# A change to a kernel

A Trainium2 kernel in raw Bass. Each change is traced through the code before it is run; then its result is given, and at the end why.

## The inputs

From the reference program:

~~~python
D_MODEL = 1024
BATCH = 1
SEQ = 256
DEPTH = 2
N_MIXERS = 2
D_FF = 4 * D_MODEL
NORM_EPS = 1e-6
GLA_HEADS = 4
GLA_DK = D_MODEL // 2 // GLA_HEADS
GLA_DV = D_MODEL // GLA_HEADS
GLA_GATE_RANK = 16
GLA_TAU = 16.0
GLA_CHUNK = 64
GLA_IN = 2 * GLA_HEADS * GLA_DK + 2 * D_MODEL + GLA_GATE_RANK
DIFF_HEADS = 8
DIFF_DH = D_MODEL // DIFF_HEADS // 2
DIFF_DV = 2 * DIFF_DH
DIFF_IN = 3 * D_MODEL
ROPE_THETA = 500000.0
ROPE_DIM = DIFF_DH // 4
Q_BLOCK = 128
N_GLA = (DEPTH + 1) // 2
N_DIFF = DEPTH // 2
EPS = 1e-6
BLOCK = 128
RET_HEADS = D_MODEL // 256
RET_DK = 256
RET_DV = 2 * RET_DK
RET_QK = RET_HEADS * RET_DK
RET_V = RET_HEADS * RET_DV
RET_IN = 2 * RET_QK + 2 * RET_V
ROPE_BASE = 10000.0
SB_HEADS = D_MODEL // 64
SB_DH = 64
SB_IN = 3 * SB_HEADS * SB_DH
D_FF_2 = 2816
CONV_W = 3
_drawn_inputs = setup_inputs
def setup_inputs(seed=0):
    out = dict(first_inputs(seed))
    for name, value in second_inputs(seed + 1).items():
        if name != "x":
            out[name + "_2"] = value
    return out
def setup_inputs(seed=0):
    import zlib
    import numpy as np
    out = dict(_drawn_inputs(seed))
    spreads = {}
    factors = {'gla_b_a': 3.28,
     'gla_b_r': 8.0,
     'gla_norm_g': 3.488,
     'diff_subln_g': 3.161,
     'sb_norm_2': 5.107,
     'ffn_norm_2': 3.095,
     'ffn_conv_b_2': 3.135,
     'final_norm_2': 2.82}
    for name, (base, spread) in spreads.items():
        noise = np.random.default_rng([zlib.crc32(name.encode()), seed]).standard_normal(out[name].shape)
        drawn = base * np.exp(spread * noise) if base else spread * noise
        out[name] = __import__('jax').numpy.asarray(drawn.astype(out[name].dtype))
    for name, factor in factors.items():
        out[name] = (out[name] * factor).astype(out[name].dtype)
    return out
~~~

## The kernel

This version passes the check below. Parts that the changes do not touch are left out, as marked.

~~~python
import math
import numpy as np
import concourse.bass as bass
from concourse import mybir
from contextlib import ExitStack
P = 128
T = 256
TT = T // P
D = 1024
KT = D // P
DEPTH = 2
F_MLP = 4 * D
EPS = 1e-6
GH_, GDK, GDV, GCH = 4, 128, 256, 64
GRANK, GTAU = 16, 16.0
DH_, DDH, DDV = 8, 64, 128
ROPE_DIM, ROPE_THETA = 16, 500000.0
# ... lines 18 to 22 left out
NSLOT = 4
CHUNK = 2048
LAMBDA_INIT = 0.8 - 0.6 * math.exp(-0.3)
NEG = -2.0 ** 100
ROUND = 1.5 * 2.0 ** 23
# ... lines 28 to 34 stand in the diff
C_DQ = C_M0 + 2 * UNITS
C_DK, C_DV, C_DO = C_DQ + 4, C_DQ + 8, C_DQ + 12
C_M1 = C_DQ + 16
C_RQ = C_M1 + 2 * UNITS
C_RK, C_RV, C_RG, C_RO = C_RQ + 4, C_RQ + 8, C_RQ + 16, C_RQ + 24
C_F0 = C_RQ + 32
C_SQ = C_F0 + 3 * GROUPS
# ... lines 42 to 44 left out
SH_T, SC_T, SH_C, SC_C, GA_T, GA_C = range(6)
PART_OF = [0, 1, 3, 4, 2, 5]
ROW_GATES = (GA_T, 6 + GA_T, 6 + GA_C)
ADA_PARTS = 6 * DEPTH
ADA_STEPS = ADA_PARTS * KT
ADA_RING = 4
COL_C = 0
COL_ADAB = COL_C + KT
# ... lines 53 to 58 left out
NCOL = COL_CONV + 2 * 2 * FT * (CONV + 1)
# ... lines 60 to 62 left out
S_CAUS = S_SCAN + T
# ... lines 64 to 66 left out
S_INVF = S_NO + P
S_ONE = S_INVF + ROPE_DIM // 2
S_HALF = S_ONE + 1
NSHP = S_HALF + 8
# ... lines 71 to 78 left out
def build(nc, x_d, pos_d, stream_d, ada_d, cols_d, shp_d, retc_d, wa_d, wa2_d, br_d, gng_d, lam_d, sub_d,
# ... lines 80 to 85 left out
    with ctx:
# ... lines 87 to 97 left out
        acc = sb("acc", [P, D])
        ada_offset = nc.sbuf_base
        ada = sb("ada", [P, ADA_RING, D])
        cols = sb("cols", [P, NCOL])
        shp = sb("shp", [P, NSHP])
        mod = sb("mod", [P, ADA_PARTS * KT])
# ... lines 104 to 148 left out
        hid_hi = at("hid_hi", 7168, [2, 2, T], f32r)
        hid_lo = at("hid_lo", 8192, [2, 2, T], f32r)
# ... lines 151 to 185 left out
        ps = ctx.enter_context(nc.psum_tensor("ps", [P, 8, 512], f32))
# ... lines 187 to 193 left out
        ada_more = [sem(f"ada_more{i}") for i in range(ADA_RING)]
        ada_half = sem("ada_half")
        ada_step = sem("ada_step")
        ada_pe = sem("ada_pe")
        srow_done = sem("srow_done")
        ada_mm = sem("ada_mm")
        mod_done = sem("mod_done")
# ... lines 201 to 217 left out
        fc_tr = sem("fc_tr")
        hh_done = sem("hh_done")
        hl_done = sem("hl_done")
# ... lines 221 to 253 left out
        relu_done = sem("relu_done")
        sqh_done = sem("sqh_done")
        hid_done = sem("hid_done")
# ... lines 257 to 264 left out
        dtr_act = sem("dtr_act")
# ... lines 266 to 297 left out
        sq_done = sem("sq_done")
        rqk_done = sem("rqk_done")
        block = ctx.enter_context(nc.Block())
        (TR_N0, TR_GO, TR_N1, TR_N2, TR_DO, TR_N3, TR_N4, TR_RA, TR_RB, TR_N5, TR_N6, TR_N7) = range(12)
# ... lines 302 to 317 left out
        def split_of(stage, t, b):
            return HL_BASE[stage] + 4 * t + b + 1
# ... lines 320 to 323 left out
        def early_slot(s):
            r = s - ADA_RING
            if 0 <= r < 2 * NSLOT:
                return raw[:, r // 2, (r % 2) * D:(r % 2 + 1) * D], early_in[r], 16
            return ada[:, s % ADA_RING, :], ada_in[s % ADA_RING], 16 if s < ADA_RING else 32
        def slot_visit(c):
            return c if isinstance(c, tuple) else (c % NSLOT, c // NSLOT)
# ... lines 331 to 340 stand in the diff
            return (4, 6, 2)[p % 3]
        def bcast(ap, n):
# ... lines 343 to 345 left out
        def _(sp):
            sp.dma_start(cols[:, :], cols_d).then_inc(cols_in, 16)
            for s in range(2 * KT):
                part, k = s % 2, s // 2
                if s >= ADA_RING + 2 * NSLOT:
                    if part:
                        sp.wait_ge(ada_pe, (s - 2 * NSLOT - ADA_RING) // 2 + 1)
                    else:
                        sp.wait_ge(ada_step, s - 2 * NSLOT - ADA_RING + 2)
                if s == 2:
                    sp.dma_start(x[:, :, :], x_d).then_inc(x_in, 16)
                if s == 3:
                    sp.dma_start(shp[:, :], shp_d).then_inc(shp_in, 16)
                first = (part * KT + k) * P
                place, landed, _ = early_slot(s)
                sp.dma_start(place, ada_d[first:first + P, :]).then_inc(landed, 16)
            for c in range(NSLOT):
                sp.wait_ge(ada_step, ADA_RING + 2 * c + 2)
                sp.wait_ge(ada_pe, ADA_RING // 2 + c + 1)
                sp.dma_start(raw[:, c, :], stream_d[c * P:(c + 1) * P, :]).then_inc(raw_in[c], 16)
            with sp.Fori(1, NCHUNK // NSLOT) as i:
                for s in range(NSLOT):
                    sp.wait_ge(lo_done[s], i)
                    sp.dma_start(raw[:, s, :], stream_d[bass.ds((i * NSLOT + s) * P, P), :]).then_inc(raw_in[s], 16)
# ... lines 370 to 378 left out
        def _(pool):
# ... lines 380 to 394 left out
            def ada_load(s):
                pool.wait_ge(ada_step, s - ADA_RING + 1)
                pool.dma_start(ada[:, s % ADA_RING, :], ada_d[s * P:(s + 1) * P, :]).then_inc(ada_more[s % ADA_RING], 16)
# ... lines 398 to 402 left out
            pool.wait_ge(hl_done, 4)
            pool.memset(g_q[:, :, :, :, :], 0.0).then_inc(qzero, 1)
            for s in range(2 * KT + ADA_RING, 5 * KT):
                ada_load(s)
            pool.wait_ge(*y_read(Y_GR, 3))
            gate_bias(0)
            for h in range(GH_):
# ... lines 410 to 423 stand in the diff
                inverse_rms(stat[:, 1, 2 * h:2 * h + 2], stat[:, 0, 2 * h:2 * h + 2], 2, DDV).then_inc(drs, 1)
            for s in range(10 * KT + 6 + ADA_RING, 11 * KT + ADA_RING):
                ada_load(s)
            norm(3)
            gate_bias(2)
            for s in range(11 * KT + ADA_RING, ADA_STEPS):
                ada_load(s)
            pool.wait_ge(ada_step, ADA_STEPS)
            pool.dma_start(retc[:, :], retc_d).then_inc(retc_in, 16)
            pool.wait_ge(ada_mm, ADA_PARTS)
            pool.dma_start(acc[:, :], fg_d).then_inc(fg_in, 16)
            for t in range(TT):
                pool.wait_ge(mean_done, TT * 4 + t + 1)
                pool.tensor_tensor(rstd[:, 4 + 2 * t:6 + 2 * t], ssq[:, 10 + 2 * t:12 + 2 * t],
                                   shp[:, S_HALF:S_HALF + 2], ALU.pow).then_inc(rstd_done, 1)
            pool.dma_start(acc[:, :], fn_d).then_inc(fn_in, 16)
# ... lines 440 to 445 left out
        def _(act):
            ac = Count(act_chain)
            def hi(c):
                if not isinstance(c, tuple) and c >= NCHUNK:
                    return
                s, v = slot_visit(c)
                act.wait_ge(raw_in[s], v * 16 + 16)
                if isinstance(c, tuple) or v:
                    act.wait_ge(used[s], v)
                act.activation(w_hi[:, s, :], raw[:, s, :], ACT.Copy).then_inc(hi_done[s], 1)
            def square(x_count, n, dst=sq_out):
# ... lines 457 to 459 left out
                part = slice(half * 512, (half + 1) * 512)
                act.activation(dst[:, t, part], x[:, t, part], ACT.Square, scale=D ** -0.5,
                               accum_out=ssq[:, 2 * half + t:2 * half + t + 1]).then_inc(ssq_done, 1)
            def square_scaled(n):
                t, half = n // 2, n % 2
                act.wait_ge(xf_done, n + 1)
                part = slice(half * 512, (half + 1) * 512)
                act.activation(sq_fg[t][:, half, :], xn[:, t, part], ACT.Square, scale=D ** -0.5,
                               accum_out=ssq[:, 6 + 2 * half + t:7 + 2 * half + t]).then_inc(ssq_done, 1)
            def norm_tile(stage, t, scale_col, bias_col):
                for b in range(4):
                    if b % 2 == 0:
                        act.wait_ge(tr_done, 4 * stage + 2 * t + b // 2 + 1)
                    for kt in (2 * b, 2 * b + 1):
                        src = ps[:, 4 + 2 * t + kt // 4, (kt % 4) * P:(kt % 4 + 1) * P]
                        last = act.activation(h32[:, kt, t * P:(t + 1) * P], src, ACT.Identity,
                                              bias=bias_col(kt) if bias_col else 0.0, scale=scale_col(kt))
                    last.then_inc(hh_done, 1)
            def evacuate(i, n, landed, func):
                t, which = n // 2, n % 2
                act.wait_ge(*landed)
# ... lines 481 to 546 left out
            act.activation(maskr[:, P:4 * P], shp[:, S_CAUS:S_CAUS + 3 * P], ACT.Copy).then_inc(mask_done, 1)
# ... lines 548 to 558 left out
            act.activation(g_t[:, :, :], g_t[:, :, :], ACT.Ln, bias=shp[:, S_ONE:S_ONE + 1]).then_inc(ln_done, 1)
# ... lines 560 to 588 left out
            hi(C_M0)
            hi(C_M0 + 1)
            act.wait_ge(gsc_done, 2)
            boundary(1, X_GLA, TR_N1, lambda kt: gsc[:, KT + kt:KT + kt + 1],
# ... lines 593 to 626 stand in the diff
                     lambda kt: mod[:, (6 + SH_T) * KT + kt:(6 + SH_T) * KT + kt + 1], C_DQ)
            def d_features(dst, n):
                for b in range(4):
                    act.wait_ge(dtr, n + b + 1)
                    act.activation(dst[:, 2 * b:2 * b + 2, :].rearrange("p k t -> p (k t)"), ps[:, 4 + b, :],
                                   ACT.Copy).then_inc(dtr_act, 1)
            for c in range(C_DQ, C_DQ + 3):
# ... lines 634 to 780 left out
        def _(dve):
# ... lines 782 to 785 left out
            def lo(c):
                if not isinstance(c, tuple) and c >= NCHUNK:
                    return
                s, v = slot_visit(c)
                dve.wait_ge(hi_done[s], v + 1)
                dve.tensor_tensor(w_lo[:, s, :], raw[:, s, :], w_hi[:, s, :].bitcast(f32), ALU.subtract)\
                    .then_inc(lo_done[s], 1)
            def add_step(s, k, place, landed, fill, inc=1):
                dve.wait_ge(landed, fill)
                for half, done in ((slice(0, 512), ada_half), (slice(512, D), ada_step)):
                    rows, ck = place[:, half], csil[:, k:k + 1]
                    if k == 0:
                        dve.tensor_scalar(acc[:, half], rows, ck, None, ALU.mult).then_inc(done, inc)
                    else:
                        dve.wait_ge(done, s)
                        dve.scalar_tensor_tensor(acc[:, half], rows, ck, acc[:, half], ALU.mult, ALU.add)\
                            .then_inc(done, inc)
            def steps(first, n):
                for s in range(first, first + n):
                    if s % KT == 0:
                        dve.wait_ge(ada_mm, s // KT)
                    add_step(s, s % KT, ada[:, s % ADA_RING, :], ada_more[s % ADA_RING], 16 * ((s - 2 * KT) // ADA_RING + 1))
            def finish_part(p, bank):
                dve.wait_ge(ada_mm, p + 1)
                dve.tensor_tensor(mod[:, p * KT:(p + 1) * KT], ps[:, bank, 0:KT],
                                  cols[:, COL_ADAB + p * KT:COL_ADAB + (p + 1) * KT], ALU.add).then_inc(mod_done, 1)
# ... lines 812 to 827 left out
            def norm_split(stage):
                for b in range(4):
                    pair = slice(2 * b, 2 * b + 2)
                    dve.wait_ge(hh_done, 4 * stage + b + 1)
                    if b < 3:
                        link(dve.tensor_copy(h_hi[:, pair, :], h32[:, pair, :]))
                    dve.tensor_tensor(h_lo[:, pair, :], h32[:, pair, :], h_hi[:, pair, :].bitcast(f32), ALU.subtract)\
                        .then_inc(hl_done, 1)
            def split_tile(stage, t, first, n):
                for b in range(first, first + n):
                    part = slice(2 * b, 2 * b + 2), slice(t * P, (t + 1) * P)
                    dve.wait_ge(hh_done, split_of(stage, t, b))
                    link(dve.tensor_copy(h_hi[:, *part], h32[:, *part]))
                    dve.tensor_tensor(h_lo[:, *part], h32[:, *part], h_hi[:, *part].bitcast(f32), ALU.subtract)\
                        .then_inc(hl_done, 1)
            def split_stage(stage, dst, src_hi):
                for b in range(4):
                    dve.wait_ge(hh_done, HL_BASE[stage] + b + 1)
                    dve.tensor_tensor(dst[:, 2 * b:2 * b + 2, :].rearrange("p k t -> p (k t)"), ps[:, 4 + b, :],
                                      src_hi[:, 2 * b:2 * b + 2, :].rearrange("p k t -> p (k t)").bitcast(f32),
                                      ALU.subtract).then_inc(hl_done, 1)
            def make_diag(p):
                dve.wait_ge(mod_done, p + 1)
                for kt in range(KT):
                    last = dve.tensor_scalar(diag[:, kt, :], ident, mod[:, p * KT + kt:p * KT + kt + 1], None, ALU.mult)
                last.then_inc(diag_done, 1)
            def row_gate(n):
                dve.wait_ge(ada_mm, ROW_GATES[n] + 1)
                dve.wait_ge(gate_in, 16 * (n + 1))
                for j in range(2):
                    half = slice(j * 512, (j + 1) * 512)
                    last = dve.tensor_tensor(row[:, half], row[:, half], ps[:, 6 + j, :], ALU.subtract)
                last.then_inc(mod_done, 1)
# ... lines 861 to 867 left out
            def add_plain(y, b):
                dve.wait_ge(*y_written(y, b))
                half = slice((b % 2) * 512, (b % 2 + 1) * 512)
                dve.tensor_tensor(x[:, b // 2, half], x[:, b // 2, half], ps[:, b, :], ALU.add).then_inc(x_done, 1)
            def boundary(add, y, k, stage, c0):
                add(y, 0)
                add(y, 1)
                norm_mean(k, 0)
                scale_tile(k, 0)
                add(y, 2)
                split_tile(stage, 0, 0, 3)
                add(y, 3)
# ... lines 880 to 887 stand in the diff
            def angles():
                dve.wait_ge(small_in, 16 * 7)
                link(dve.tensor_copy(stat[:, 0, 0:TT], posi[:, :]))
                for t in range(TT):
                    last = dve.tensor_scalar(ang[:, 0, t, :], shp[:, S_INVF:S_INVF + 8], stat[:, 0, t:t + 1], None,
# ... lines 893 to 922 left out
            dve.tensor_reduce(lamc[:, 0:2], lamp[:, :, :], AX, ALU.add).then_inc(lam_sum, 1)
# ... lines 924 to 994 left out
            for b in range(2):
                dve.wait_ge(sc_mm, b + 1)
                dve.tensor_tensor(g_sm[:, 2 * b:2 * b + 2, :, :].rearrange("p h t k -> p (h t) k"),
                                  ps[:, 4 + b, :].rearrange("p (a k) -> p a k", a=4),
                                  bcast(shp[:, S_GLAM:S_GLAM + P], 4), ALU.mult).then_inc(sm_done, 1)
            def state(h):
# ... lines 1001 to 1008 left out
                dve.scalar_tensor_tensor(st[:, 2, :], st[:, 1, :], el[:, 4 * h + 2:4 * h + 3], kv[2],
                                         ALU.mult, ALU.add).then_inc(st_done, 1)
# ... lines 1011 to 1013 left out
            for b in range(4):
                dve.wait_ge(*y_written(Y_GR, b))
                half = slice((b % 2) * 512, (b % 2 + 1) * 512)
                dve.tensor_tensor(g_r[:, b // 2, half], ps[:, b, :], row[:, half], ALU.add).then_inc(y_dve, 1)
# ... lines 1018 to 1034 left out
            steps(4 * KT + 4, 4)
            lo(C_GO + 4)
            norm_scale(1, SC_C)
            lo(C_GO + 5)
# ... lines 1039 to 1095 stand in the diff
            def rotate(q, done):
                v = q[:, :, :].rearrange("p t (g k) -> p t g k", k=DDH)
                x1, x2 = v[:, :, :, 0:8], v[:, :, :, 8:16]
# ... lines 1099 to 1107 left out
                each(ALU.mult, r[1], a2, sin)
                each(ALU.mult, r[2], a2, cos)
                link(each(ALU.mult, r[3], a1, sin))
# ... lines 1111 to 1140 stand in the diff
                m = d_st[:, r, 0, :].rearrange("p (i t) -> p i t", i=2)
                dve.tensor_reduce(m[:, :, 1], ps[:, b:b + 2, 0:2 * P], AX, ALU.max, negate=True)
                dve.tensor_reduce(m[:, :, 0], ps[:, b:b + 2, 2 * P:3 * P], AX, ALU.max, negate=True).then_inc(ds_max, 1)
            def d_combine(h):
                r, par = h % 3, h % 2
# ... lines 1146 to 1187 left out
            steps(10 * KT + 6, 2)
            lo(C_DO + 4)
            norm_scale(3, 6 + SC_C)
            lo(C_DO + 5)
# ... lines 1192 to 1198 stand in the diff
                t, half = b // 2, slice((b % 2) * 512, (b % 2 + 1) * 512)
                dve.wait_ge(x_done, X_M1 - 3 + b)
                dve.tensor_tensor(xn[:, t, half], x[:, t, half], acc[:, half], ALU.mult).then_inc(xf_done, 1)
            def both_means(t):
                dve.wait_ge(ssq_done, ssq_before(4) + 4 * t + 4)
                link(dve.scalar_tensor_tensor(ssq[:, 10 + 2 * t:11 + 2 * t], ssq[:, t:t + 1], EPS, ssq[:, 2 + t:3 + t],
                                              ALU.add, ALU.add))
                link(dve.scalar_tensor_tensor(ssq[:, 11 + 2 * t:12 + 2 * t], ssq[:, 10 + 2 * t:11 + 2 * t], EPS,
                                              ssq[:, 6 + t:7 + t], ALU.mult, ALU.add))
                dve.tensor_tensor(ssq[:, 11 + 2 * t:12 + 2 * t], ssq[:, 11 + 2 * t:12 + 2 * t], ssq[:, 8 + t:9 + t],
                                  ALU.add).then_inc(mean_done, 1)
# ... lines 1210 to 1229 left out
            for n in range(2 * RH_):
                dst, h = (r_q, n) if n < RH_ else (r_k, n - RH_)
                dve.wait_ge(*((fc_tr, 2 * 2 + n + 1) if n < 2 else multiplied(C_RQ + n)))
# ... lines 1233 to 1271 left out
            def ffn(layer, c0):
                def earlier_taps(g, value):
                    G = GROUPS * layer + g
                    dve.wait_ge(cv_act if value else cg_act, G + 1)
# ... lines 1276 to 1283 left out
                    last.then_inc(cv_dve if value else cg_dve, 1)
                c = c0 + 4
                for g in range(GROUPS):
                    G = GROUPS * layer + g
                    par = g % 2
                    earlier_taps(g, 0)
                    lo(c)
                    earlier_taps(g, 1)
# ... lines 1292 to 1297 stand in the diff
                    lo(c + 1)
                    c += 2
                    if 0 < g < GROUPS - 1:
# ... lines 1301 to 1306 left out
            def s_soft(p):
# ... lines 1308 to 1310 left out
                dve.scalar_tensor_tensor(s_b[:, p % 3, 1, :, :], ps[:, s_bank(p):s_bank(p) + 2, 0:3 * P], 0.0,
                                         s_b[:, p % 3, 0, :, :], ALU.max, ALU.add).then_inc(spm, 1)
# ... lines 1313 to 1338 left out
        def _(pe):
            def chunk_ready(c):
                s, v = slot_visit(c)
                pe.wait_ge(hi_done[s], v + 1)
                pe.wait_ge(lo_done[s], v + 1)
                return s
            def rows(c, lhs_hi, lhs_lo, start, stop, bank_free=None):
                s = chunk_ready(c)
                def step(k, t, n, p):
                    first = start and k == 0 and p == 0
                    if first and bank_free:
                        pe.wait_ge(*bank_free(2 * t + n))
                    lhs = (lhs_hi, lhs_hi, lhs_lo)[p](k, t)
                    w = (w_hi, w_lo, w_hi)[p][:, s, k * D + n * 512:k * D + (n + 1) * 512]
                    return pe.matmul(ps[:, 2 * t + n, :], lhs, w, start=first, stop=stop and k == 1 and p == 2)
                if stop:
                    for t in range(TT):
                        for n in range(2):
                            for k in range(2):
                                for p in range(3):
                                    last = step(k, t, n, p)
                            if 2 * t + n < 3:
                                last.then_inc(y_part, 1)
                else:
                    for k in range(2):
                        for t in range(TT):
                            for p in range(3):
                                for n in range(2):
                                    last = step(k, t, n, p)
                last.then_inc(used[s], 1)
            def last_two(a, b, lhs, ready, between):
                slots = chunk_ready(a), chunk_ready(b)
                for t in range(TT):
                    for n in range(2):
                        for second, s in enumerate(slots):
                            if t == n == 0 and second:
                                pe.wait_ge(*ready)
                            for k in range(2):
                                high, low = lhs(second, k, t)
                                for p in range(3):
                                    w = (w_hi, w_lo, w_hi)[p][:, s, k * D + n * 512:k * D + (n + 1) * 512]
                                    last = pe.matmul(ps[:, 2 * t + n, :], (high, high, low)[p], w, start=False,
                                                     stop=second == k == 1 and p == 2)
                            if t == n == 1 and not second:
                                last.then_inc(used[s], 1)
                                between()
                        if 2 * t + n < 3:
                            last.then_inc(y_part, 1)
                last.then_inc(used[slots[1]], 1)
            def norm_tile(k, t):
                pe.wait_ge(nd_done, TT * k + t + 1)
                for kt in range(KT):
                    last = pe.transpose(ps[:, 4 + 2 * t + kt // 4, (kt % 4) * P:(kt % 4 + 1) * P],
                                        xn[:, t, kt * P:(kt + 1) * P], ident)
                    if kt % 4 == 3:
                        last.then_inc(tr_done, 1)
            def first_two(c0, k, stage, i):
                slots = chunk_ready(c0), chunk_ready(c0 + 1)
                for t in range(TT):
                    for second, s in enumerate(slots):
                        for kt in range(KT):
                            if not second and kt % 2 == 0:
                                pe.wait_ge(hl_done, split_of(stage, t, kt // 2))
# ... lines 1402 to 1408 left out
                            if second and t == 1 and kt == 1:
                                turn(i, 0)
                        last.then_inc(used[s] if t else fc_mm, 1)
            def turn(i, which):
                pe.wait_ge(fc_done, 4 * i + 3 + which)
                for f in range(2):
                    for t in range(TT):
                        last = pe.transpose(ps[:, 4 + which, f * T + t * P:f * T + (t + 1) * P],
# ... lines 1417 to 1436 stand in the diff
                def lhs(second, k, t):
                    kt = 2 * (i0 + second) + k
                    return hb[:, kt, t * P:(t + 1) * P], lb[:, kt, t * P:(t + 1) * P]
                return lhs
            def h_rows(c, i, n, bank_free=None, hb=h_hi, lb=h_lo, fresh=None):
                kt = 2 * (i % 4)
                if fresh is not None:
# ... lines 1444 to 1452 stand in the diff
                        wh, wl = w_hi[:, s, first:first + P], w_lo[:, s, first:first + P]
                        pe.matmul(out, wh, h_hi[:, kt, :], start=kt == 0, stop=False)
                        pe.matmul(out, wh, h_lo[:, kt, :], start=False, stop=False)
                        last = pe.matmul(out, wl, h_hi[:, kt, :], start=False, stop=kt == KT - 1)
                last.then_inc(used[s], 1)
            def transposes(stage, src, ready):
                for b in range(4):
                    pe.wait_ge(*ready(b))
                    if stage == TR_RB:
                        pe.wait_ge(hl_done, HL_BASE[TR_RA] + b + 1)
# ... lines 1463 to 1477 left out
            def sum_part(p, bank):
                pe.wait_ge(ada_step, max(p + 1, 2) * KT)
                if p:
                    pe.wait_ge(mod_done, p)
                for j in range(KT):
                    last = pe.matmul(ps[:, bank, j:j + 1], acc[:, j * P:(j + 1) * P], shp[:, S_ONE:S_ONE + 1],
                                     start=True, stop=True)
                last.then_inc(ada_mm, 1)
            def gate():
# ... lines 1487 to 1491 left out
            def row_gate(n):
                pe.wait_ge(ada_step, (ROW_GATES[n] + 1) * KT)
                for j in range(2):
                    last = pe.matmul(ps[:, 6 + j, :], shp[:, S_NO:S_NO + P], acc[:, j * 512:(j + 1) * 512],
                                     start=True, stop=True)
                last.then_inc(ada_mm, 1)
            pe.wait_ge(csil_done, 1)
            for k in range(KT):
                place, landed, fill = early_slot(2 * k + 1)
                pe.wait_ge(landed, fill)
# ... lines 1502 to 1552 left out
            pe.wait_ge(mod_done, 4)
# ... lines 1554 to 1560 left out
            def chunk_states(h):
# ... lines 1562 to 1568 left out
                for c, out in enumerate((ps[:, b, 0:GDV], ps[:, b + 1, 0:GDV], ps[:, b, GDV:2 * GDV])):
                    part = slice((c % 2) * GCH, (c % 2 + 1) * GCH)
# ... lines 1571 to 1591 left out
            h_rows(C_GO, 0, 4, fresh=TR_GO)
            h_rows(C_GO + 1, 1, 4, fresh=TR_GO)
            pe.wait_ge(hl_done, HL_BASE[TR_GO + 1])
# ... lines 1595 to 1641 stand in the diff
                        pe.wait_ge(dtr_act, b + 1)
                    for j in range(2):
                        for t in range(TT):
                            kt = 2 * b + j
                            last = pe.transpose(ps[:, 4 + b, j * T + t * P:j * T + (t + 1) * P],
# ... lines 1647 to 1667 stand in the diff
            def d_scores(h):
                if h >= 3:
# ... lines 1670 to 1681 left out
            pe.wait_ge(dtr_act, 8)
# ... lines 1683 to 1685 left out
            for h in range(DH_):
                par = h % 2
# ... lines 1688 to 1700 left out
                pe.matmul(o(1), d_at[:, par, 0:P], v(0), start=True, stop=False)
                pe.matmul(o(1), d_at[:, par, P:2 * P], v(1), start=False, stop=True)
                pe.matmul(o(0), d_at[:, par, 2 * P:3 * P], v(0), start=True, stop=True).then_inc(do_mm, 1)
            transposes(TR_DO, d_o, lambda b: (o_done, GH_ + 2 * b + 2))
            h_rows(C_DO, 0, 4, fresh=TR_DO)
            h_rows(C_DO + 1, 1, 4, fresh=TR_DO)
# ... lines 1707 to 1713 stand in the diff
                    pe.wait_ge(c_dve, N_C_RET + n - 3)
                cols_chunk(C_RQ + n, 4 + n % 4)
                if n == 2:
                    turn(2, 1)
            for i in range(4):
                h_rows(C_RV + i, i, 4)
# ... lines 1720 to 1747 left out
            pe.wait_ge(hl_done, HL_BASE[TR_RA + 1])
# ... lines 1749 to 1757 left out
            pe.wait_ge(hl_done, HL_BASE[TR_RB] + 3)
            last_two(C_RO + 6, C_RO + 7, h_pair(2), (hl_done, HL_BASE[TR_RB + 1]), lambda: norm_tile(5, 0))
            def ffn(layer, c0, stage):
                B = GROUPS * layer
                def up(g, value):
                    if g >= 2:
                        pe.wait_ge(cv_dve if value else cg_dve, B + g - 1)
                    cols_chunk(ffn_chunk(c0, g, value), 4 + 2 * (g % 2) + value)
# ... lines 1766 to 1780 stand in the diff
                done = 2 * UNITS + B + GROUPS
                pe.wait_ge(hid_done, done - 1)
                last_two(ffn_chunk(c0, GROUPS - 2, 2), ffn_chunk(c0, GROUPS - 1, 2), hidden, (hid_done, done),
                         (lambda: norm_tile(6, 0)) if layer == 0 else (lambda: None))
# ... lines 1785 to 1846 left out
def shape_constants():
    shp = np.zeros((P, NSHP), np.float32)
# ... lines 1849 to 1852 left out
    shp[:, S_CAUS:S_CAUS + 2 * P] = np.tile(np.where(c <= r, 0.0, NEG), 2)
# ... lines 1854 to 1872 left out
def stream(inputs):
    def cols(w, first, n):
        w = w[:, first:first + n].reshape(KT, P, n // 256, 256)
        return list(w.transpose(2, 1, 0, 3).reshape(n // 256, P, CHUNK))
    def rows(w, first=0, n=D):
        w = w[:, first:first + n]
        k = w.shape[0] // 256
        return list(w.reshape(k, 2, P, n).transpose(0, 2, 1, 3).reshape(k, P, CHUNK))
    out = []
    g = inputs["gla_w_in"][0]
    hk = GH_ * GDK
# ... lines 1884 to 1893 stand in the diff
    out += mlp(1)
    r = inputs["ret_w_in_2"][0]
    qk = RH_ * RDK
    out += cols(r, 0, qk) + cols(r, qk, qk)
    for n in range(4):
        out += rows(r, 2 * qk + n * D)
    out += rows(inputs["ret_w_out_2"][0])
    def ffn(layer):
# ... lines 1902 to 1910 stand in the diff
    out += ffn(1)
    assert len(out) == NCHUNK
    return np.concatenate(out, axis=0)
def kernel(**inputs):
# ... lines 1915 to 1923 left out
    cols = np.concatenate([per_feature(a[n]) for n in ("c", "ada_b", "norm_g", "ret_norm_2", "ffn_norm_2", "sb_norm_2",
# ... lines 1925 to 1927 left out
    shp, retc = shape_constants()
# ... lines 1929 to 1954 left out
~~~

## The check

Each version is built for the chip and then run in the instruction-level simulator with its race detector on. The run must end, and the outputs must be finite and agree with the reference within bounds. A version can fail by a data race, a semaphore race, a deadlock, NaN or inf, wrong values, a read of memory that it has not written, or a refusal by the build. The simulator fills memory that was never written with NaN and refuses most reads of bytes that still belong to an earlier tile. The race detector takes semaphore waits and drains, with what follows from them, as order. Queue order serves between TensorE's matmuls and transposes, except in the row-tile case below; on another engine it does not order a compute instruction's write after an earlier compute instruction's read, whatever the distance. It also counts as data races, when nothing orders them, two engines on one PSUM bank and 32-partition quadrant, reads included; two matmuls from different row tiles of one tiling mode into one bank and quadrant; and two Pool instructions in which different Q7 cores both read or both write the same 16 partitions, the cores being counted from each operand's start partition. A wait on an engine's compute instruction covers its earlier compute instructions. Most reads of SBUF or PSUM bytes last written under another tensor's name are refused, padding included.

## Change 1, to the kernel above

~~~diff
--- before.py
+++ after.py
@@ -28,7 +28,7 @@
 TURN = (6.28125, 0.0019350051879882812, 3.0199159819e-07)
 PI32 = 3.1415925
 UNITS = F_MLP // 256
-MLP_UNROLL, MLP_BODIES = 4, 3
+ADA_IN_MLP = {u: (2, 3, 3)[(u - 1) % 3] for u in range(1, 13)}
 GROUPS = FT // 2
 C_GV, C_GQ, C_GK, C_GR, C_GO = 0, 4, 6, 8, 12
 C_M0 = 16
@@ -331,10 +331,14 @@
         def multiplied(c):
             s, v = slot_visit(c)
             return used[s], v + 1
+        def mlp_up(c0, u):
+            return c0 + u if u < 2 else c0 + 2 * u - 2
+        def mlp_down(c0, u):
+            return c0 + 2 * u + 3 if u < UNITS - 2 else c0 + UNITS + u
         def ffn_chunk(c0, g, part):
             if part == 2:
-                return c0 + 3 * GROUPS - 1 if g == GROUPS - 1 else ffn_chunk(c0, g + 1, 1) + 1
-            return c0 + (part if g == 0 else 3 * g - 1 + part)
+                return c0 + 3 * GROUPS - (GROUPS - g) if g >= GROUPS - 3 else ffn_chunk(c0, g + 1, 1) + 1
+            return c0 + (part if g == 0 else 3 * g - 1 + part - (g == GROUPS - 1))
         def d_bank(h):
             return (2, 4, 6)[h % 3]
         def s_bank(p):
@@ -410,14 +414,11 @@
                 pool.wait_ge(gsq_done, 2 * h + 2)
                 inverse_rms(stat[:, 1, 2 * h:2 * h + 2], stat[:, 0, 2 * h:2 * h + 2], 2, GDV).then_inc(grs_done, 1)
             norm(1)
-            with pool.Fori(0, MLP_BODIES) as i:
-                for k in range(KT):
-                    pool.wait_ge(ada_step, i * KT + (5 * KT + k - ADA_RING + 1))
-                    pool.dma_start(ada[:, k % ADA_RING, :], ada_d[bass.ds((i * KT + (5 * KT + k)) * P, P), :])\
-                        .then_inc(ada_more[k % ADA_RING], 16)
+            for s in range(5 * KT, 9 * KT + ADA_RING):
+                ada_load(s)
             norm(2)
             gate_bias(1)
-            for s in range(8 * KT, 10 * KT + 6 + ADA_RING):
+            for s in range(9 * KT + ADA_RING, 10 * KT + 6 + ADA_RING):
                 ada_load(s)
             for h in range(DH_):
                 pool.wait_ge(do_act, h + 1)
@@ -593,34 +594,24 @@
                      lambda kt: mod[:, SH_C * KT + kt:SH_C * KT + kt + 1], C_M0, 0, ACT.Relu)
             def mlp(layer, c0):
                 B = UNITS * layer
-                def unit(u, par, later, landed):
-                    act.wait_ge(*landed)
-                    if later:
-                        act.wait_ge(hid_done, u - 1)
+                for u in range(UNITS):
+                    par = u % 2
+                    act.wait_ge(*((fc_tr, 2 * layer + u + 1) if u < 2 else multiplied(mlp_up(c0, u))))
+                    if u >= 2:
+                        act.wait_ge(hid_done, B + u - 1)
                     act.activation(m_r[:, par, :], ps[:, 4 + par, :], ACT.Relu).then_inc(relu_done, 1)
-                    act.wait_ge(relu_done, u + 1)
+                    if u >= 2:
+                        hi(mlp_up(c0, u) + 4)
+                        act.wait_ge(*multiplied(mlp_down(c0, u - 2)))
+                    act.wait_ge(relu_done, B + u + 1)
                     act.activation(hid_hi[:, par, :, :].rearrange("p f t -> p (f t)"), m_r[:, par, :], ACT.Square)\
                         .then_inc(sqh_done, 1)
-                unit(B, 0, False, (fc_tr, 2 * layer + 1))
-                unit(B + 1, 1, False, (fc_tr, 2 * layer + 2))
-                hi(c0 + 4)
-                hi(c0 + 5)
-                hi(c0 + 6)
-                with act.Fori(0, MLP_BODIES) as it:
-                    for j in range(MLP_UNROLL):
-                        c = c0 + 3 + 2 * j
-                        unit(it * MLP_UNROLL + (B + 2 + j), j % 2, True, multiplied((c % NSLOT, it * 2 + c // NSLOT)))
-                        for c in (c + 4, c + 5):
-                            hi((c % NSLOT, it * 2 + c // NSLOT))
-                c = c0 + 7 + 2 * MLP_UNROLL * MLP_BODIES
-                for i in range(2 + MLP_UNROLL * MLP_BODIES, UNITS):
-                    unit(B + i, i % 2, True, multiplied(c - 4))
-                    if layer == 0 and i == UNITS - 1:
+                    if layer == 0 and u == UNITS - 1:
                         gate_row()
-                    hi(c)
-                    if i < UNITS - 1:
-                        hi(c + 1)
-                    c += 2
+                    if u < 2:
+                        hi(c0 + 4 + u)
+                    elif u < UNITS - 1:
+                        hi(mlp_up(c0, u) + 5)
             mlp(0, C_M0)
             act.wait_ge(gsc_done, 3)
             boundary(2, X_M0, TR_N2, lambda kt: gsc[:, 2 * KT + kt:2 * KT + kt + 1],
@@ -880,8 +871,11 @@
                 split_tile(stage, 0, 3, 1)
                 norm_mean(k, 1)
                 scale_tile(k, 1)
+                if k == 2:
+                    lo(c0 + 2)
                 split_tile(stage, 1, 0, 4)
-                lo(c0 + 2)
+                if k != 2:
+                    lo(c0 + 2)
                 lo(c0 + 3)
             def early_step(k):
                 add_step(2 * k, k, *early_slot(2 * k), 2)
@@ -1039,57 +1033,37 @@
             row_gate(0)
             dve.wait_ge(mod_done, GA_T + 1)
             boundary(add_gated, Y_GOUT, 1, TR_N1, C_M0)
-            def mlp(layer, c0, with_ada):
+            def mlp(layer, c0):
                 B = UNITS * layer
-                def unit(u, par):
-                    dve.wait_ge(relu_done, u + 1)
+                part = 5
+                for u in range(UNITS):
+                    par = u % 2
+                    dve.wait_ge(relu_done, B + u + 1)
                     dve.tensor_tensor(m_sq[:, par, :], m_r[:, par, :], m_r[:, par, :], ALU.mult).then_inc(sq_done, 1)
-                    dve.wait_ge(sq_done, u + 1)
-                    dve.wait_ge(sqh_done, u + 1)
+                    if u >= 2:
+                        lo(mlp_up(c0, u) + 4)
+                    dve.wait_ge(sq_done, B + u + 1)
+                    dve.wait_ge(sqh_done, B + u + 1)
                     dve.tensor_tensor(hid_lo[:, par, :, :].rearrange("p f t -> p (f t)"), m_sq[:, par, :],
                                       hid_hi[:, par, :, :].rearrange("p f t -> p (f t)").bitcast(f32), ALU.subtract)\
                         .then_inc(hid_done, 1)
-                unit(B, 0)
-                if layer == 1:
-                    steps(11 * KT, 2)
-                unit(B + 1, 1)
-                lo(c0 + 4)
-                lo(c0 + 5)
-                if layer == 1:
-                    steps(11 * KT + 2, 3)
-                lo(c0 + 6)
-                if layer == 1:
-                    steps(11 * KT + 5, 3)
-                with dve.Fori(0, MLP_BODIES) as it:
-                    for j in range(MLP_UNROLL):
-                        unit(it * MLP_UNROLL + (B + 2 + j), j % 2)
-                        for q in range(2):
-                            c = c0 + 7 + 2 * j + q
-                            lo((c % NSLOT, it * 2 + c // NSLOT))
-                            if with_ada and j < 2:
-                                for k in (4 * j + 2 * q, 4 * j + 2 * q + 1):
-                                    if k == 0:
-                                        dve.wait_ge(ada_mm, it + 5)
-                                    add_step(it * KT + (5 * KT + k), k, ada[:, k % ADA_RING, :],
-                                             ada_more[k % ADA_RING],
-                                             it * 32 + 16 * ((3 * KT + k) // ADA_RING + 1))
-                    if with_ada:
-                        dve.wait_ge(ada_mm, it + 6)
-                        dve.tensor_tensor(mod[:, bass.ds(it * KT + 5 * KT, KT)], ps[:, 6, 0:KT],
-                                          cols[:, bass.ds(it * KT + (COL_ADAB + 5 * KT), KT)], ALU.add)\
-                            .then_inc(mod_done, 1)
-                c = c0 + 7 + 2 * MLP_UNROLL * MLP_BODIES
-                if layer == 0:
-                    make_diag(GA_C)
-                for i in range(2 + MLP_UNROLL * MLP_BODIES, UNITS):
-                    unit(B + i, i % 2)
-                    if layer == 1 and i == UNITS - 2:
+                    if u < 2:
+                        lo(c0 + 4 + u)
+                    elif u < UNITS - 1:
+                        lo(mlp_up(c0, u) + 5)
+                    if layer == 0 and u in ADA_IN_MLP:
+                        if u > 1 and u % 3 == 1:
+                            finish_part(part, 6)
+                            part = part + 1
+                        steps(part * KT + (0, 2, 5)[(u - 1) % 3], ADA_IN_MLP[u])
+                    if layer == 0 and u == 13:
+                        finish_part(part, 6)
+                        make_diag(GA_C)
+                    if layer == 1 and 3 <= u < 7:
+                        steps(11 * KT + 2 * (u - 3), 2)
+                    if layer == 1 and u == UNITS - 2:
                         row_gate(2)
-                    lo(c)
-                    if i < UNITS - 1:
-                        lo(c + 1)
-                    c += 2
-            mlp(0, C_M0, True)
+            mlp(0, C_M0)
             norm_scale(2, 6 + SC_T)
             dve.wait_ge(gate_done, 1)
             boundary(add_gated, Y_M0, 2, TR_N2, C_DQ)
@@ -1111,30 +1085,24 @@
                 each(ALU.subtract, a1, r[0], r[1])
                 each(ALU.add, a2, r[2], r[3]).then_inc(done, 1)
                 dve.wait_ge(done, 1)
-            for e in range(3):
+            for e in range(4):
                 lo(C_DQ + e + 4)
-                steps(8 * KT + 2 * e, 2)
-            lo(C_DQ + 7)
-            steps(8 * KT + 6, 2)
+                steps(9 * KT + 2 * e, 2)
             dve.wait_ge(rope_done, 1)
             dve.wait_ge(*(y_read(Y_DQ, 3)))
             rotate(d_q, rope_q)
             for e in range(4):
                 lo(C_DK + e + 4)
                 if e == 1:
-                    finish_part(8, 4)
-                    steps(9 * KT, 4)
+                    finish_part(9, 4)
+                    steps(10 * KT, 2)
                 if e > 1:
-                    steps(9 * KT + 2 * e, 2)
+                    steps(10 * KT + 2 * e - 2, 2)
             dve.wait_ge(*(y_read(Y_DK, 3)))
             rotate(d_k, rope_k)
             for e in range(4):
                 if e < 3:
                     lo(C_DV + e + 4)
-                if e == 0:
-                    finish_part(9, 4)
-                if e < 2:
-                    steps(10 * KT + 3 * e, 3)
             def d_maxima(h):
                 dve.wait_ge(ds_mm, h + 1)
                 b, r = d_bank(h), h % 3
@@ -1192,7 +1160,7 @@
             row_gate(1)
             dve.wait_ge(mod_done, 6 + GA_T + 1)
             boundary(add_gated, Y_DOUT, 3, TR_N3, C_M1)
-            mlp(1, C_M1, False)
+            mlp(1, C_M1)
             dve.wait_ge(mod_done, 6 + GA_C + 1)
             def add_final(b):
                 add_gated(Y_M1, b)
@@ -1292,6 +1260,8 @@
                     dve.wait_ge(cv_dve, G + 1)
                     dve.wait_ge(fsilu, G + 1)
                     link(dve.tensor_tensor(f_p[:, par, :, :], f_cv[:, par, 0, :, :], f_cv[:, par, 1, :, :], ALU.mult))
+                    if g >= 2:
+                        dve.wait_ge(*multiplied(ffn_chunk(c0, g - 2, 2)))
                     link(dve.tensor_copy(hid_hi[:, par, :, :], f_p[:, par, :, :]))
                     dve.tensor_tensor(hid_lo[:, par, :, :], f_p[:, par, :, :], hid_hi[:, par, :, :].bitcast(f32),
                                       ALU.subtract).then_inc(hid_done, 1)
@@ -1417,20 +1387,20 @@
                                             fc[:, which, t, f * P:(f + 1) * P], ident)
                 last.then_inc(fc_tr, 1)
             def first_rows(a, k, stage):
-                slots = chunk_ready(a), chunk_ready(a + 1)
                 for t in range(TT):
-                    for second, s in enumerate(slots):
-                        pe.wait_ge(hl_done, split_of(stage, t, second))
+                    for i in range(3):
+                        s = (a + i) % NSLOT if t else chunk_ready(a + i)
+                        pe.wait_ge(hl_done, split_of(stage, t, i))
                         for kk in range(2):
-                            kt = 2 * second + kk
+                            kt = 2 * i + kk
                             high, low = h_hi[:, kt, t * P:(t + 1) * P], h_lo[:, kt, t * P:(t + 1) * P]
                             for p in range(3):
                                 for n in range(2):
                                     w = (w_hi, w_lo, w_hi)[p][:, s, kk * D + n * 512:kk * D + (n + 1) * 512]
                                     last = pe.matmul(ps[:, 2 * t + n, :], (high, high, low)[p], w,
                                                      start=kt == p == 0, stop=False)
-                            if second and t == kk == 0:
-                                norm_tile(k, 1)
+                        if i == 1 and t == 0:
+                            norm_tile(k, 1)
                         if t:
                             last.then_inc(used[s], 1)
             def h_pair(i0, hb=h_hi, lb=h_lo):
@@ -1444,9 +1414,11 @@
                     pe.wait_ge(hl_done, HL_BASE[fresh] + (4 if fresh in NORM_STAGES else 0) + i % 4 + 1)
                 rows(c, lambda k, t: hb[:, kt + k, t * P:(t + 1) * P], lambda k, t: lb[:, kt + k, t * P:(t + 1) * P],
                      i == 0, i == n - 1, bank_free)
-            def cols_chunk(c, bank):
+            def cols_chunk(c, bank, between=None):
                 s = chunk_ready(c)
                 for f in range(2):
+                    if f and between:
+                        between()
                     out = ps[:, bank, f * T:(f + 1) * T]
                     for kt in range(KT):
                         first = kt * T + f * P
@@ -1595,47 +1567,32 @@
             pe.wait_ge(mod_done, GA_T)
             row_gate(0)
             last_two(C_GO + 2, C_GO + 3, h_pair(2), (hl_done, HL_BASE[TR_GO + 1]), lambda: norm_tile(1, 0))
-            def mlp(layer, c0, with_ada, stage):
+            def mlp(layer, c0, stage):
                 B = UNITS * layer
-                def up(u, par, c):
-                    pe.wait_ge(relu_done, u - 1)
-                    cols_chunk(c, 4 + par)
-                def down(u, par, c, start, stop):
-                    pe.wait_ge(hid_done, u + 1)
-                    rows(c, lambda k, t: hid_hi[:, par, k, t * P:(t + 1) * P],
-                         lambda k, t: hid_lo[:, par, k, t * P:(t + 1) * P], start, stop)
+                def down(u):
+                    par = u % 2
+                    pe.wait_ge(hid_done, B + u + 1)
+                    rows(mlp_down(c0, u), lambda k, t: hid_hi[:, par, k, t * P:(t + 1) * P],
+                         lambda k, t: hid_lo[:, par, k, t * P:(t + 1) * P], u == 0, False)
                 first_two(c0, 1 + 2 * layer, stage, layer)
-                down(B, 0, c0 + 2, True, False)
-                turn(layer, 1)
-                with pe.Fori(0, MLP_BODIES) as it:
-                    for j in range(MLP_UNROLL):
-                        u = it * MLP_UNROLL + (B + 2 + j)
-                        c = c0 + 3 + 2 * j
-                        up(u, j % 2, (c % NSLOT, it * 2 + c // NSLOT))
-                        if with_ada and j == MLP_UNROLL - 1:
-                            pe.wait_ge(ada_step, it * KT + 6 * KT)
-                            pe.wait_ge(mod_done, it + 5)
-                            for k in range(KT):
-                                last = pe.matmul(ps[:, 6, k:k + 1], acc[:, k * P:(k + 1) * P],
-                                                 shp[:, S_ONE:S_ONE + 1], start=True, stop=True)
-                            last.then_inc(ada_mm, 1)
-                        down(u + (-1), (j + 1) % 2, ((c + 1) % NSLOT, it * 2 + (c + 1) // NSLOT), False, False)
-                c = c0 + 3 + 2 * MLP_UNROLL * MLP_BODIES
-                for i in range(2 + MLP_UNROLL * MLP_BODIES, UNITS):
-                    up(B + i, i % 2, c)
-                    if layer == 0 and i == UNITS - 1:
+                for u in range(2, UNITS):
+                    if layer == 0 and u >= 5 and u % 3 == 2:
+                        sum_part(u // 3 + 4, 6)
+                    if layer == 1 and u == UNITS - 2:
+                        row_gate(2)
+                    pe.wait_ge(relu_done, B + u - 1)
+                    cols_chunk(mlp_up(c0, u), 4 + u % 2, (lambda: turn(layer, 1)) if u == 2 else None)
+                    if layer == 0 and u == UNITS - 1:
+                        pe.wait_ge(mod_done, 9)
                         gate()
-                    if layer == 1 and i == UNITS - 2:
-                        row_gate(2)
-                    if i < UNITS - 1:
-                        down(B + i - 1, (i - 1) % 2, c + 1, False, False)
-                    c += 2
+                    down(u - 2)
                 def hidden(second, k, t):
                     par = (UNITS + second) % 2
                     return hid_hi[:, par, k, t * P:(t + 1) * P], hid_lo[:, par, k, t * P:(t + 1) * P]
                 pe.wait_ge(hid_done, B + UNITS - 1)
-                last_two(c - 1, c, hidden, (hid_done, B + UNITS), lambda: norm_tile(2 + 2 * layer, 0))
-            mlp(0, C_M0, True, TR_N1)
+                last_two(mlp_down(c0, UNITS - 2), mlp_down(c0, UNITS - 1), hidden, (hid_done, B + UNITS),
+                         lambda: norm_tile(2 + 2 * layer, 0))
+            mlp(0, C_M0, TR_N1)
             def d_transposes(src, n):
                 for b in range(4):
                     if n:
@@ -1647,21 +1604,17 @@
                                                 src[:, t, kt * P:(kt + 1) * P], ident)
                     last.then_inc(dtr, 1)
             first_rows(C_DQ, 2, TR_N2)
-            for i in range(2, 4):
-                h_rows(C_DQ + i, i, 4, fresh=TR_N2)
+            h_rows(C_DQ + 3, 3, 4, fresh=TR_N2)
             for i in range(4):
                 h_rows(C_DK + i, i, 4, lambda b: y_read(Y_DQ, b))
                 if i == 1:
-                    sum_part(8, 4)
+                    sum_part(9, 4)
             pe.wait_ge(rope_q, 1)
-            pe.wait_ge(mod_done, 9)
+            pe.wait_ge(mod_done, 10)
             d_transposes(d_q, 0)
             h_rows(C_DV, 0, 4, lambda b: y_read(Y_DK, b))
-            pe.wait_ge(dtr_act, 1)
-            sum_part(9, 4)
             h_rows(C_DV + 1, 1, 4)
             pe.wait_ge(rope_k, 1)
-            pe.wait_ge(mod_done, 10)
             d_transposes(d_k, 4)
             h_rows(C_DV + 2, 2, 4)
             h_rows(C_DV + 3, 3, 4)
@@ -1707,7 +1660,7 @@
             pe.wait_ge(hl_done, HL_BASE[TR_DO + 1])
             row_gate(1)
             last_two(C_DO + 2, C_DO + 3, h_pair(2), (hl_done, HL_BASE[TR_DO + 1]), lambda: norm_tile(3, 0))
-            mlp(1, C_M1, False, TR_N3)
+            mlp(1, C_M1, TR_N3)
             first_two(C_RQ, 4, TR_N4, 2)
             for n in range(2, 2 * RH_):
                 if n >= 4:
@@ -1766,15 +1719,16 @@
                 def down(g):
                     pe.wait_ge(hid_done, 2 * UNITS + B + g + 1)
                     rows(ffn_chunk(c0, g, 2), lambda k, t: hid_hi[:, g % 2, k, t * P:(t + 1) * P],
-                         lambda k, t: hid_lo[:, g % 2, k, t * P:(t + 1) * P], g == 0, g == GROUPS - 1)
+                         lambda k, t: hid_lo[:, g % 2, k, t * P:(t + 1) * P], g == 0, False)
                 first_two(c0, 5 + 2 * layer, stage, 3 + 2 * layer)
                 for g in range(1, GROUPS):
                     up(g, 0)
                     if g == 1:
                         turn(3 + 2 * layer, 1)
                     up(g, 1)
-                    if g < GROUPS - 1:
+                    if g < GROUPS - 2:
                         down(g - 1)
+                down(GROUPS - 3)
                 def hidden(second, k, t):
                     par = (GROUPS + second) % 2
                     return hid_hi[:, par, k, t * P:(t + 1) * P], hid_lo[:, par, k, t * P:(t + 1) * P]
@@ -1884,10 +1838,10 @@
     out += rows(g, 2 * hk) + cols(g, 0, hk) + cols(g, hk, hk) + rows(g, 2 * hk + D) + rows(inputs["gla_w_o"][0])
     def mlp(layer):
         up, down = cols(inputs["mlp_w1"][layer], 0, F_MLP), rows(inputs["mlp_w2"][layer])
-        res = [up[0]]
-        for i in range(1, UNITS):
-            res += [up[i], down[i - 1]]
-        return res + [down[-1]]
+        res = up[:2]
+        for i in range(2, UNITS):
+            res += [up[i], down[i - 2]]
+        return res + down[-2:]
     out += mlp(0)
     d = inputs["diff_w_in"][0]
     out += rows(d, 0) + rows(d, D) + rows(d, 2 * D) + rows(inputs["diff_w_o"][0])
@@ -1902,9 +1856,11 @@
         w = inputs["ffn_w_up_2"][layer]
         gate, value, down = cols(w, 0, F_FFN), cols(w, F_FFN, F_FFN), rows(inputs["ffn_w_down_2"][layer])
         res = [gate[0], value[0]]
-        for i in range(1, GROUPS):
+        for i in range(1, GROUPS - 2):
             res += [gate[i], value[i], down[i - 1]]
-        return res + [down[-1]]
+        for i in range(GROUPS - 2, GROUPS):
+            res += [gate[i], value[i]]
+        return res + down[-3:]
     out += ffn(0)
     s = inputs["sb_w_in_2"][0]
     out += cols(s, 0, D) + cols(s, D, D) + rows(s, 2 * D) + rows(inputs["sb_w_out_2"][0])
~~~

### Trace

1. The diff in order.
- `MLP_UNROLL, MLP_BODIES` go and `ADA_IN_MLP` maps u = 1..12 to step counts.
- `mlp_up` and `mlp_down` are new, and `ffn_chunk` gets a new tail order.
- Pool replaces its `Fori` with `ada_load(s)` for 40..75, then 76 onward.
- Act `mlp` is unrolled: `m_r`, `hid_hi`, `relu_done`, `sqh_done`, `hi(...)`.
- DVE `boundary` moves `lo(c0 + 2)` for k == 2.
- DVE `mlp` is unrolled: `m_sq`, `hid_lo`, `lo(...)`, ada steps, `finish_part(part, 6)`, `make_diag`, `row_gate(2)`.
- The diff-attention part has ada parts 9 and 10 where it had 8, 9 and 10.
- FFN on DVE gains a wait on `multiplied(ffn_chunk(c0, g - 2, 2))`.
- PE: `first_rows` takes three chunks, `cols_chunk` gets `between`, `mlp` lags `down` by two units, `sum_part` moves, and FFN `down` is reordered.
- `stream` is reordered for mlp and ffn.

2. MLP stream order against indices. UNITS = 4096/256 = 16. `res = up[:2]`, then pairs up[i], down[i-2] for i = 2..15, then `down[-2:]`: 2 + 28 + 2 = 32 chunks. `mlp_up` gives 0, 1, 2, 4, ..., 28. `mlp_down` gives 3, 5, ..., 29 for u = 0..13, then 30 and 31. These match the stream, and `C_DQ = C_M0 + 2 * UNITS` still holds.

3. First trips: can PE, Act and DVE start? `first_two` uses c0 and c0+1. Act u=0 waits for `fc_tr` of `turn(i, 0)`, then does `hi(c0 + 4)`, whose slot 0 is freed by `first_two`. Act u=1 waits for `turn(layer, 1)`, now inside `cols_chunk(c0+2)` after f=0. That needs `relu_done` >= B+1 (given at u=0) and c0+2 split, which `boundary` does. The turn writes bank 5 between two complete groups of bank 4, so no open group loses its written bits. There is no cycle here.

4. Is `hid_hi[par]` overwritten while down(u-2) reads it? Act holds `act.wait_ge(*multiplied(mlp_down(c0, u - 2)))` before the Square, and DVE writes `hid_lo` only after `sqh_done` >= B+u+1. PE at u=2 issues up(2) and then `down(0)`, which needs `hid_done` >= B+1. For `m_r`, Act waits for `hid_done` >= B+u-1, and that increment follows both DVE reads and, through `sqh_done`, the Act read. `m_sq` at u follows `relu_done` u+1, which follows that same `hid_done`. All are ordered.

5. Ada steps. u=1: steps(40, 2); u=2: steps(42, 3); u=3: steps(45, 3). At u=4 `finish_part(5, 6)` waits for `ada_mm` >= 6, from PE `sum_part(5, 6)` at u=5. PE gets there after up(4) and down(2), needing `hid_done` >= 3 and `ada_step` >= 48, both already given. The last: u=12 runs steps(69, 3), PE sums part 8 at u=14, and DVE finishes it at u=13 after unit 13's `hid_done`. PE before u=14 needs only down(11). Pool's `ada_load(75)` waits for `ada_step` >= 72, met at u=12. Parts 9 and 10 continue at 72..79 and 80..85, then `steps(10 * KT + 6, 2)`. The chain is whole.

6. Which chunks are split in the MLP? A slot advances only through `hi` and `lo` of every chunk, so every index must appear once. On entry c0..c0+3 are covered: `hi(C_M0)`, `hi(C_M0 + 1)` and `lo(C_GO + 4)`, `lo(C_GO + 5)` come before the boundary, and DVE `boundary` adds `lo(c0 + 2)` and `lo(c0 + 3)`.
New loop: u=0 gives 4 and u=1 gives 5. u=2 gives up+4 = 6 and up+5 = 7. u=8 gives 18 and 19. u=14 gives 30 and 31. u=15 gives up+4 = 32, and `elif u < UNITS - 1` is false, so up+5 = 33 is not issued. The total is 2 + 14 + 13 = 29 chunks, 4..32.
Old code: 4, 5, 6, then 24 in the loop (7..30), then 31 and 32 at i=14, then `hi(c)` and `lo(c)` with c=33 at i=15. That is 30 chunks, 4..33.
So C_M0 + 33 = C_DQ + 1 has lost both its `hi` and its `lo`.

7. Does another printed line supply it? Between Act's `mlp(0, C_M0)` and `boundary(2, ...)` stands only the wait on `gsc_done`. On DVE stand `norm_scale`, the `gate_done` wait and `boundary`, which for k == 2 splits only c0+2 and c0+3. Afterwards DVE runs `lo(C_DQ + e + 4)`, starting at C_DQ+4. Act's boundary body is left out, but it is unchanged, as are the DVE helpers left out. On DVE the whole `boundary` sequence shows no c0+1. Nothing added takes over the old call.

8. Follow slot 1. C_DQ = 48, so C_DQ+1 = 49, slot 1, v = 12. PE `first_rows(C_DQ, 2, TR_N2)` at t=0, i=1 calls `chunk_ready(49)`, that is `hi_done[1]` >= 13 and `lo_done[1]` >= 13. Chunk 45 in slot 1 brought both to 12. Could chunk 53 raise them by accident? Its `hi` waits for `raw_in[1]` >= 13*16+16, and SP reloads slot 1 for it only after `lo_done[1]` >= 13. It also waits for `used[1]` >= 13, which needs PE's use of chunk 49. DVE's `lo(53)` waits for `hi_done[1]` >= 14. None can move.

9. Does DVE or Act rescue PE through another path? PE stops before `norm_tile(k, 1)`, so tile 1's transposes never come and Act's `tr_done` wait for that tile stalls. DVE's split of tile 1 stalls on `hh_done`. SP waits for `lo_done[1]`. Pool later waits on steps that DVE never reaches. The stop is complete.

10. Remaining places. `first_rows` with three chunks would wait for `split_of(stage, 0, 2)` before `norm_tile`, and DVE splits tile 0's blocks 0..3 before tile 1, so that is sound. FFN order: GROUPS = 11, the down tail sits at c0+30..32, gate 10 at 28 and value 10 at 29, matching the stream. In the ffn, down(7) is issued at g=8 and down(8) after the loop, then `last_two`. The new `multiplied` wait at g=10 is for down(8) at c0+30, and PE issues that after up(10), with no need of `hid_done` for g=10. `mlp(1)` has the same gap at C_RQ+1.

11. Weighing: the ada, hidden-buffer and bank hand-offs close by the waits quoted. The missing split of chunk C_DQ+1 holds on every schedule and sits before any later doubt. The forecast is a hang, with PE waiting in `first_rows` on slot 1's thirteenth split.

Verdict before the run: it deadlocks (chance of passing: 5 in 100).

### Result

The version deadlocked.

~~~text
DeadlockException: Deadlock detected!
simulate(): machine quiescent with 23 timeline(s) still parked — deadlock:
  core 0 I-13464: parked on SemWait { wait: SyncWait { sync_type: semaphore, id: 109, ant_name: Some("lo_done1"), wait_mode: sem_ge_reg, wait_value: None, wait_reg: Some("SP_SP___fori_150_i_snap_153") }, receive_overhead_ns: 0 }
  core 0 I-2963: parked on SemWait { wait: SyncWait { sync_type: semaphore, id: 156, ant_name: Some("hh_done"), wait_mode: sem_ge_imm, wait_value: Some(21), wait_reg: None }, receive_overhead_ns: 7 }
  core 0 I-371: parked on SemWait { wait: SyncWait { sync_type: semaphore, id: 133, ant_name: Some("ada_step"), wait_mode: sem_ge_imm, wait_value: Some(73), wait_reg: None }, receive_overhead_ns: 8 }
  core 0 I-6661: parked on SemWait { wait: SyncWait { sync_type: semaphore, id: 105, ant_name: Some("hi_done1"), wait_mode: sem_ge_imm, wait_value: Some(13), wait_reg: None }, receive_overhead_ns: 12 }
[cut]
~~~

## Trying a fix

Step 6 found it: no `hi` or `lo` for c0+33. `hi_done1` at 13 is PE's wait of step 8; `lo_done1` is SP's, `hh_done` at 21 likely DVE's tile 1, `ada_step` at 73 Pool's `ada_load(76)`. The message is cut. `mlp(1)` shares the slip.

~~~diff
--- before.py
+++ after.py
@@ -611,5 +611,5 @@
                     if u < 2:
                         hi(c0 + 4 + u)
-                    elif u < UNITS - 1:
+                    else:
                         hi(mlp_up(c0, u) + 5)
             mlp(0, C_M0)
@@ -1050,5 +1050,5 @@
                     if u < 2:
                         lo(c0 + 4 + u)
-                    elif u < UNITS - 1:
+                    else:
                         lo(mlp_up(c0, u) + 5)
                     if layer == 0 and u in ADA_IN_MLP:
~~~

At u = 15 `mlp_up` + 5 is c0+33, so each layer splits 4 to 33 again. Its slot was last held by c0+29, `mlp_down(c0, 13)`, whose multiplication Act has already awaited before the Square, so `hi` closes no cycle and `lo` follows it. The remaining risk is a fault that the hang hid in the later parts: the three-chunk `first_rows`, ada parts 9 and 10, or the FFN tail. Their counts agree on the printed lines. Chance of passing: 82 in 100.

The patched version passed the check.

The pass confirms the cause: with c0+33 split, PE gets past `first_rows` and the run ends correctly. The patch cures the fault and gives up nothing of the change, since both `mlp` loops keep their new order. It mends `mlp(1)` and `C_RQ + 1` by the same lines. Neither hunk was run alone, and the patched version was not run on a chip.

## Why change 1 failed

The rule comes from the code: a wait for `v + 1` needs one increment for each earlier visit of the slot and one for visit v itself. Before the change, `hi(c)` and `lo(c)` at the last unit, outside the `if i < UNITS - 1`, supplied that last one. The Trainium skill's page "Debugging Trainium Hangs" lists an unsatisfiable semaphore wait as a cause of hangs, so a chip would hang too.

The trace in hindsight. One claim in step 10 is false, without effect on the verdict: `first_rows` does not wait for `split_of(stage, 0, 2)` before `norm_tile`. The call stands under `if i == 1 and t == 0`, so it comes before the wait of i = 2. Step 6 decided the case by its count, and step 8 gave PE's printed wait exactly and ruled out a rise from chunk 53.

Step 7 rested partly on left-out lines, Act's `boundary` body. The message settles that nothing there split chunk 49 in time. The patched version's pass also supports, for the simulator, the ada, hidden-buffer and FFN hand-offs closed in steps 3 to 5 and 10.

To carry over. When a loop that prefetches ring chunks is unrolled or its consumers are lagged, list the chunk indices it issues, the last trips included, and check that none is left out or repeated and that they run on to the first index issued by the next stage, on every engine that advances the slot's count.
